# Hybrid block with attention, a state-space branch, gating and convolutional feed-forward network

A Trainium2 kernel in raw Bass, and a series of changes to it. Each change is traced through the code, then its result is given.

The kernel runs one trunk block over 528 tokens: a normalised input projection in units of 128 columns, four attention heads, a state-space branch in four rounds, gated mixing, and a feed-forward part with a three-tap convolution over 22 pairs of column blocks. Each fp32 weight tile is split into a rounded part `hi` on the scalar engine and a remainder `lo` on the vector engine, and the tensor engine sums three products of the parts in PSUM. The sync engine loads weights into two `raw` slots and moves `u`, `y` and the output, while Pool builds constants and does elementwise work. Every engine runs its own instruction stream, and counting semaphores such as `unit_done`, `xt_copied`, `cv_v` and `out_done` order all accesses to shared buffers. Buffers of different phases are laid over one another in SBUF, and the two-slot tiles `ut`, `cv`, `yo` and `yt` alternate by step.

## The inputs

The reference program's inputs, by name, type and shape:

~~~text
x: float32 [1, 512, 1024]
meta_tokens: float32 [16, 1024]
norm1_g: float32 [1, 1024]
w_in: float32 [1, 1024, 3328]
q_norm_g: float32 [1, 64]
k_norm_g: float32 [1, 64]
ssm_a_re: float32 [1, 32, 64]
ssm_a_im: float32 [1, 32, 64]
ssm_log_step: float32 [1, 32]
ssm_b_re: float32 [1, 32, 64, 16]
ssm_b_im: float32 [1, 32, 64, 16]
ssm_c_re: float32 [1, 32, 16, 64]
ssm_c_im: float32 [1, 32, 16, 64]
ssm_d: float32 [1, 32, 16]
w_glu: float32 [1, 512, 512]
b_glu: float32 [1, 512]
w_attn_proj: float32 [1, 256, 1024]
w_ssm_proj: float32 [1, 512, 1024]
w_o: float32 [1, 1024, 1024]
norm2_g: float32 [1, 1024]
w_up: float32 [1, 1024, 5632]
conv_w: float32 [1, 3, 5632]
conv_b: float32 [1, 5632]
w_down: float32 [1, 2816, 1024]
~~~

## The kernel

This version passes the check below. Parts that the changes do not touch are left out, as marked.

~~~python
from contextlib import ExitStack
import concourse.bass as bass
from concourse import mybir
F32 = mybir.dt.float32
F32R = mybir.dt.float32r
BF16 = mybir.dt.bfloat16
ALU = mybir.AluOpType
ACT = mybir.ActivationFunctionType
P = 128
D = 1024
SEQ = 512
META = 16
L = META + SEQ
LATE0 = 12
LL = L - LATE0
HL, HLL = L // 2, LL // 2
KD = D // P
HEADS, DH = 4, 64
SBW = HEADS * DH
SW = 512
GROUPS, GH, ST = 32, 16, 64
KS = SW // P
PAIRS = GROUPS // 2
FFN = 2816
KF = FFN // P
EPS = 1e-6
TT_ROWS = 88
NTT = L // TT_ROWS
T8 = 8
NC = L // T8
RP = PAIRS // 4
ROUNDS = 4
UT = 11
NEG = -1e30
TWO_PI = 6.283185307179586
# ... lines 36 to 38 left out
ROUND_MAGIC = 12582912.0
PI_BELOW = 3.1415925
A_RE_MAX = -1e-4
BC_DMAS = 6
Q_LAST = 512
GELU_A, GELU_B = 1.5957691216057308, 0.044715
# ... lines 45 to 49 left out
REGIONS = ((0, 0, 0, 12, 256), (0, 244, 1, 128, 256),
           (1, 0, 0, 256, 528), (2, 0, 1, 256, 528),
           (3, 0, 2, 256, 528), (3, 272, 3, 384, 528), (3, 416, 4, 512, 528))
BANK_COLS = (372, 272, 272, 432)
BANK_OFF = (0, 372, 644, 916)
ATT_COLS = 1348
Q_SPLIT = 256
STEPS = {4: [("norm", 0)], 5: [("prep", 0), ("norm", 1)], 7: [("state", 0)],
# ... lines 58 to 65 left out
MOVES = {2: [("u_write", 0)], 3: [("u_write", 1)], 4: [("u_write", 2), ("u_read", 0)],
# ... lines 67 to 70 left out
ROW_ARE, ROW_AIM, ROW_STEP, ROW_SKIP = 0, 32, 64, 96
COL_CW, COL_CB, COL_N1, COL_N2, COL_BG, COL_QG, COL_KG, NCOLS = 0, 132, 176, 184, 192, 196, 197, 198
def norm_of(i):
    return (True, i, U_K + i) if i < 2 else (False, i - 2, U_Q + i - 2)
def gate_of(unit):
    return unit - U_GATE if unit < U_GLU else unit - U_GATE2 + U_GLU - U_GATE
def is_gate(unit):
    return U_GATE <= unit < U_GLU or U_GATE2 <= unit < U_PROJ
def overlap(region, other):
    return max(region[3], other[3]), min(region[4], other[4])
def hybrid_trunk(nc, x, meta_tokens, norm1_g, w_in, q_norm_g, k_norm_g, ssm_a_re, ssm_a_im,
                 ssm_log_step, ssm_b_re, ssm_b_im, ssm_c_re, ssm_c_im, ssm_d, w_glu, b_glu,
                 w_attn_proj, w_ssm_proj, w_o, norm2_g, w_up, conv_w, conv_b, w_down, out):
    u_dram = nc.dram_tensor("u_dram", (SW, T8, NC), F32, kind="Internal").ap()
    y_dram = nc.dram_tensor("y_dram", (SW, T8, NC), F32, kind="Internal").ap()
    ctx = ExitStack()
    with ctx:
        def alloc(stack, name, shape, dt=F32):
            return stack.enter_context(nc.sbuf_tensor(name, shape, dt))
        def sb(name, shape, dt=F32):
            return alloc(ctx, name, shape, dt)
        def sem(name):
            return ctx.enter_context(nc.semaphore(name))
        ps = ctx.enter_context(nc.psum_tensor("ps", [P, 8, 512], F32))
# ... lines 95 to 156 left out
        early.close()
        scr = ExitStack()
        under = ExitStack()
        yT = alloc(under, "yT", [P, KS, T8, NC])
        gh = alloc(under, "gh", [P, KS, L], F32R)
        gl = alloc(under, "gl", [P, KS, L], F32R)
        soft = alloc(under, "soft", [P, ATT_COLS])
        prob = alloc(under, "prob", [P, ATT_COLS])
        under.close()
        mh = alloc(scr, "mh", [P, KD, LL], F32R)
        ml = alloc(scr, "ml", [P, KD, LL], F32R)
        pad2 = alloc(scr, "pad2", [P, 3 * KS * L + 2 * ATT_COLS - 2 * KD * LL + 16])
        sh = alloc(scr, "sh", [P, KS, L], F32R)
        sl = alloc(scr, "sl", [P, KS, L], F32R)
        gt = [alloc(scr, f"gt{i}", [P, L]) for i in range(2)]
        qz = [alloc(scr, f"qz{i}", [P, LL]) for i in range(2)]
        scr.close()
        mix.close()
        late = ExitStack()
        sqh = [alloc(late, f"sqh{i}", [P, LL]) for i in range(2)]
        acc = alloc(late, "acc", [P, LL])
        nv = alloc(late, "nv", [P, LL])
        ut = [alloc(late, f"ut{i}", [P, 2, LL]) for i in range(2)]
        cv = [alloc(late, f"cv{i}", [P, 2, SEQ]) for i in range(2)]
        ah = alloc(late, "ah", [P, KF, SEQ], F32R)
# ... lines 182 to 281 left out
        pool_link = sem("pool_link")
        def psum2(bank, width, part=slice(0, P)):
            return ps[part, bank:bank + 2, 0:width]
        def halves(ap, width):
            return ap.rearrange("p (b c) -> p b c", c=width)
        def linker(eng, link):
            count = [0]
            def wait_for(ins):
                count[0] += 1
                ins.then_inc(link, 1)
                eng.wait_ge(link, count[0])
            return wait_for
        block = ctx.enter_context(nc.Block())
        @block.sync
        def _(sp):
            def in_cols(c0):
                return w_in[0].rearrange("(k p) c -> p k c", p=P)[:, :, c0:c0 + P]
            def load(slot, parts):
                at = 0
                for src in parts:
                    n = src.shape[1] * src.shape[2]
                    sp.dma_start(raw[slot][:, at:at + n].rearrange("p (k c) -> p k c", c=src.shape[2]),
                                 src).then_inc(raw_in[slot], 16)
                    at += n
            def halved(src):
                k = src.shape[1]
                return [src[:, 0:(k + 1) // 2, :], src[:, (k + 1) // 2:k, :]]
# ... lines 309 to 328 left out
            def up_source(f, part):
                src = w_up[0].rearrange("(k p) c -> p k c", p=P)
                return halved(src[:, :, bass.ds(f * P + part * FFN, P)])
            def down_source(m, half):
                src = w_down[0].rearrange("(k p) c -> p k c", p=P)[:, half * UT:(half + 1) * UT, :]
                return halved(src[:, :, bass.ds(m * P, P)])
            sp.dma_start(xtok[0:META, 0, :], meta_tokens).then_inc(x_in[0], 16)
            sp.dma_start(xtok[META:TT_ROWS, 0, :], x[0, 0:TT_ROWS - META, :]).then_inc(x_in[0], 16)
            rest = x[0, TT_ROWS - META:SEQ, :].rearrange("(i p) d -> p i d", p=TT_ROWS)
            sp.dma_start(xtok[0:TT_ROWS, 1:3, :], rest[:, 0:2, :]).then_inc(x_in[1], 16)
            sp.dma_start(xtok[0:TT_ROWS, 3:NTT, :], rest[:, 2:NTT - 1, :]).then_inc(x_in[2], 16)
            load(0, source(0))
            load(1, source(1))
            def u_write(r):
                sp.wait_ge(drained, r + 1)
                sp.dma_start(u_dram[r * P:(r + 1) * P], uy[:, r % 2]).then_inc(u_out[r], 16)
            def u_read(r):
                sp.wait_ge(u_out[r], 16)
                if r >= 2:
                    sp.wait_ge(y_ps, r - 1)
                src = u_dram[r * P:(r + 1) * P].rearrange("(g h) j c -> j h g c", h=GH)
                for j in range(T8):
                    p0 = GH * (T8 - 1 - j)
                    sp.dma_start(uc[p0:p0 + GH, r % 2], src[j]).then_inc(u_in[r], 16)
            def toep_move(r):
                sp.wait_ge(kern_set, r + 1)
                for j in range(T8):
                    p0 = GH * (T8 - 1 - j)
                    sp.dma_start(toep[p0:p0 + GH, :, GH * j:P],
                                 kern[:, :, 0:P - GH * j]).then_inc(kern_out[r], 16)
            def y_write(r):
                sp.wait_ge(yg_set, r + 1)
                dst = y_dram[r * P:(r + 1) * P].rearrange("(g h) j c -> j h g c", h=GH)
                for j in range(T8):
                    sp.dma_start(dst[j], yg[GH * j:GH * (j + 1)]).then_inc(y_out[r], 16)
            def y_read(_):
                for r in range(ROUNDS):
                    sp.wait_ge(y_out[r], 16 * T8)
                sp.wait_ge(st_set, ROUNDS)
                sp.wait_ge(y_ps, ROUNDS)
                sp.dma_start(yT[:], y_dram.rearrange("(r p) j c -> p r j c", p=P)).then_inc(y_in, 16)
# ... lines 370 to 380 left out
            def store(m, s):
                sp.wait_ge(yt_set, m + 1)
                dst = out[0].rearrange("(t p) c -> p t c", p=P)[:, :, bass.ds(m * P, P)]
                sp.dma_start(dst, yt[s][:]).then_inc(out_done[s], 16)
            def down_load(m):
                for half in range(2):
                    sp.wait_ge(lo_ready, m * 2 + (U_DOWN - 1 + half))
                    load(half, down_source(m, half))
            down_load(0)
# ... lines 390 to 396 left out
            for s in range(2):
                sp.wait_ge(out_done[s], 16 * KD // 2)
        @block.gpsimd
        def _(pool):
# ... lines 401 to 410 left out
            link(pool.affine_select(out=ident[:], in_=ident[:], compare_op=ALU.not_equal, fill=1.0,
                                    base=0, pattern=[[-1, P]], channel_multiplier=1))
            pool.memset(ones[:], 1.0).then_inc(masks_set, 1)
            pool.wait_ge(masks_set, 1)
            link(pool.memset(blocks[:], 0.0))
            link(pool.memset(blocks[0:DH, 0:DH], 1.0))
# ... lines 417 to 438 left out
            link(pool.memset(pw[:, 0, 0, :], 1.0))
            pool.memset(pw[:, 1, 0, :], 0.0).then_inc(masks_set, 1)
            pool.wait_ge(masks_set, 2)
            def cmul(o, a, b, t):
                link(pool.tensor_tensor(o[0], a[0], b[0], ALU.mult))
                link(pool.tensor_tensor(t, a[1], b[1], ALU.mult))
                link(pool.tensor_tensor(o[0], o[0], t, ALU.subtract))
                link(pool.tensor_tensor(o[1], a[0], b[1], ALU.mult))
                link(pool.tensor_tensor(t, a[1], b[0], ALU.mult))
                link(pool.tensor_tensor(o[1], o[1], t, ALU.add))
            def both(ap):
                return ap[:, 0], ap[:, 1]
# ... lines 451 to 519 left out
            link(pool.tensor_tensor(sm[:, S_D4, :], sm[:, S_D2, :], sm[:, S_D2, :], ALU.mult))
            link(pool.tensor_tensor(sm[:, S_D2, :], sm[:, S_D4, :], sm[:, S_D4, :], ALU.mult))
            pool.tensor_copy(decay[:, :, 1:NC], sm[:, S_D2, :].unsqueeze(2)
                             .broadcast_to([P, PAIRS, NC - 1])).then_inc(rot_set, 1)
            def head_q(h):
                if h >= 2:
                    pool.wait_ge(z_ps, h - 1)
                part = slice(DH * (h % 2), DH * (h % 2) + DH)
                pool.tensor_copy(qz[h % 2][part, :], qT[part, h // 2, 0:LL]).then_inc(qz_set, 1)
                pool.wait_ge(qz_set, h + 1)
            for unit in range(U_PROJ):
                for name, i in STEPS.get(unit, []):
                    if name == "prep" and i + 1 < ROUNDS:
                        input_map(i + 1)
                    if name == "readout" and i + 1 < ROUNDS:
                        output_map(i + 1)
                    if name == "readout" and i + 1 == ROUNDS:
                        pool.wait_ge(y_ps, ROUNDS)
                        pool.wait_ge(yg_set, ROUNDS)
                        pool.wait_ge(normed, 4)
                        link(pool.memset(qz[0][DH:P, :], 0.0))
                        link(pool.memset(qz[1][0:DH, :], 0.0))
                        head_q(0)
                        head_q(1)
                    if name == "values" and i + 2 < HEADS:
                        head_q(i + 2)
                if is_gate(unit):
                    i = gate_of(unit)
                    pool.wait_ge(gate_exp, i + 1)
                    pool.tensor_scalar(gate[i], gate[i], 1.0, None, ALU.add).then_inc(gate_one, 1)
                    pool.wait_ge(gate_one, i + 1)
            for m in range(KD):
                pool.wait_ge(m_gated, m + 1)
                pool.tensor_tensor(ma[m % 2][:], ma[m % 2][:], mb[m % 2][:], ALU.add)\
                    .then_inc(m_sum, 1)
            for m in range(KD):
                pool.wait_ge(h_sq, m + 1)
                if m == 0:
                    pool.tensor_copy(acc[:], sqh[0][:]).then_inc(h_acc, 1)
                else:
                    pool.wait_ge(h_acc, m)
                    pool.tensor_tensor(acc[:], acc[:], sqh[m % 2][:], ALU.add).then_inc(h_acc, 1)
            def product(f, s):
                pool.wait_ge(silu_a, f + 1)
                pool.wait_ge(cv_v, f * 2 + 2)
                pool.tensor_tensor(cv[s][:, 1], cv[s][:, 0], cv[s][:, 1], ALU.mult)\
                    .then_inc(act_p, 1)
# ... lines 567 to 570 left out
        def _(act):
            link = linker(act, act_link)
            def split(unit, slot, n):
                act.wait_ge(raw_in[slot], (unit - slot) * 16 + 32)
                if not isinstance(unit, int) or unit >= 2:
                    act.wait_ge(unit_done, unit - 1)
                act.activation(hi[slot][:, 0:n * P], raw[slot][:, 0:n * P], ACT.Copy)\
                    .then_inc(hi_ready, 1)
            rows = [(stack[:, 1, :], conv_w[0].rearrange("j (m c) -> (j m) c", c=P)[0:P, :]),
# ... lines 580 to 585 left out
                    (stack[69:70, 2, 0:DH], k_norm_g), (stack[69:70, 2, DH:P], k_norm_g)]
            for dst, src in rows:
                act.dma_start(dst, src).then_inc(par_in, 16)
            for c, (b_in, c_in) in enumerate(((ssm_b_re, ssm_c_re), (ssm_b_im, ssm_c_im))):
                act.dma_start(braw[:, c], b_in[0].rearrange("(r g) p h -> (g p) r h", g=2))\
                    .then_inc(bc_in, 16)
                for d in range(2):
                    act.dma_start(cdup[:, c, :, d, :],
                                  c_in[0].rearrange("(t g) h p -> (g h) t p", g=8)).then_inc(bc_in, 16)
            act.preload_act_table_set("natural_log_exp_and_others")
            for i in range(NTT):
                if i in (0, 1, 3):
                    act.wait_ge(x_in[(i + 1) // 2], 32 if i == 0 else 16)
                rows = slice(0, TT_ROWS)
                act.activation(ps[rows, 6:8, :], halves(xtok[rows, i, :], 512), ACT.Square,
                               accum_out=ssx[rows, 0, i:i + 1]).then_inc(ss_x, 1)
                act.wait_ge(ss_x, i + 1)
            act.wait_ge(rx_ready, 1)
            link(act.activation(ssx[rows, 1, :], ssx[rows, 0, :], ACT.Ln))
            act.activation(ssx[rows, 1, :], ssx[rows, 1, :], ACT.Exp, scale=-0.5).then_inc(ss_x, 1)
            act.wait_ge(rb_ps, 1)
            act.activation(halves(rb[:], HL), psum2(6, HL), ACT.Copy).then_inc(rb_set, 1)
            for k in range(KD):
                act.wait_ge(xt_ps, k + 1)
                act.activation(halves(hT[:, k], HL), psum2(4 + 2 * (k % 2), HL), ACT.Copy)\
                    .then_inc(xt_copied, 1)
                act.wait_ge(xn_set, k + 1)
                act.activation(xh[:, k], qT[:, k % 2], ACT.Copy).then_inc(xh_set, 1)
                if k == 1:
                    split(0, 0, KD)
                if k == 3:
                    split(1, 1, KD)
# ... lines 618 to 629 left out
            def norm(i):
                is_k, t, _ = norm_of(i)
                w = L if is_k else LL
                act.wait_ge(ss_v, i + 1)
                link(act.activation(ta[:, 0:w], tb[:, 0:w], ACT.Ln))
                act.activation(ta[:, 0:w], ta[:, 0:w], ACT.Exp, scale=-0.5).then_inc(rs_a, 1)
            def prep(r):
                act.wait_ge(g_t, r + 1)
                for c in range(2):
                    ins = act.activation(win[:, c], ps[:, 4 + c, :], ACT.Copy)
                ins.then_inc(win_set, 1)
            def readout(r):
                act.wait_ge(y_ps, r + 1)
                act.wait_ge(normed, 4 if r else 2)
                if r:
                    act.wait_ge(yg_set, r)
                act.activation(halves(ta, HL), psum2(6, HL), ACT.Square).then_inc(y_sq, 1)
                act.wait_ge(y_arg, r + 1)
                act.activation(ta, ta, ACT.Exp, scale=-1.0).then_inc(y_sq, 1)
# ... lines 649 to 658 left out
            def suffix(h):
                act.wait_ge(suf_ps, h + 1)
                act.wait_ge(soft_set, h + 1)
                for b in range(4):
                    ins = act.activation(prob[:, BANK_OFF[b]:BANK_OFF[b] + BANK_COLS[b]],
                                         ps[:, 4 + b, 0:BANK_COLS[b]], ACT.Exp)
                ins.then_inc(prob_set, 1)
            def values(h):
                act.wait_ge(av_ps, h + 1)
                part = slice(DH * (h % 2), DH * (h % 2) + DH)
                act.activation(atth[part, h // 2, 0:Q_SPLIT - LATE0],
                               ps[part, 4, 0:Q_SPLIT - LATE0], ACT.Copy)
                act.activation(atth[part, h // 2, Q_SPLIT - LATE0:LL], ps[part, 5, 0:L - Q_SPLIT],
                               ACT.Copy).then_inc(ath_set, 1)
            def gelu(i):
                if i == 0:
                    act.wait_ge(y_in, 16)
                for r in (2 * i, 2 * i + 1):
                    act.activation(gh[:, r].rearrange("p (c j) -> p c j", j=T8),
                                   yT[:, r].rearrange("p j c -> p c j"), ACT.Copy)\
                        .then_inc(gh_set, 1)
            steps = {"norm": norm, "prep": prep, "readout": readout, "scores": scores,
                     "suffix": suffix, "values": values, "gelu": gelu}
            def evacuate(unit):
# ... lines 683 to 710 left out
                else:
# ... lines 712 to 718 left out
                    for mm in range(2):
                        m = 2 * (unit - U_GLU) + mm
                        act.wait_ge(glu_val, m + 1)
                        act.activation(sh[:, m], gt[mm][:], ACT.Copy).then_inc(sh_set, 1)
            def tiles_of(unit):
                return 6 if U_PROJ <= unit < U_WO else KD
# ... lines 725 to 735 left out
            for m in range(KD):
# ... lines 737 to 739 left out
                if m >= 2:
                    act.wait_ge(h_acc, m - 1)
                act.activation(sqh[m % 2][:], hT[:, m, LATE0:L], ACT.Square).then_inc(h_sq, 1)
                act.activation(xh[:, m, 0:LL], hT[:, m, LATE0:L], ACT.Copy,
                               scale=cols[:, COL_N2 + m:COL_N2 + m + 1]).then_inc(zh_set, 1)
            act.wait_ge(ss2_v, 1)
            link(act.activation(rb[:, 0:LL], nv[:], ACT.Ln))
            act.activation(rb[:, 0:LL], rb[:, 0:LL], ACT.Exp, scale=-0.5).then_inc(r2_a, 1)
            act.preload_act_table_set("silu_and_others")
            def cast_product(f, s):
                act.wait_ge(act_p, f + 1)
                act.activation(ah[:, bass.ds(f, 1), :].rearrange("p a c -> p (a c)"), cv[s][:, 1],
                               ACT.Copy).then_inc(ah_set, 1)
            def up(f, s, tiles=KD):
                for part in range(2):
# ... lines 755 to 759 left out
                    act.activation(cv[s][:, part], ut[s][:, part, 2:2 + SEQ], ACT.Identity,
                                   bias=cols[:, bass.ds(m + COL_CB, 1)],
                                   scale=cols[:, bass.ds(m + COL_CW, 1)]).then_inc(cv_a, 1)
                if not (isinstance(f, int) and f < 1):
                    cast_product(f - 1, 1 - s)
                act.wait_ge(cv_v, f * 2 + 1)
                act.activation(cv[s][:, 0], cv[s][:, 0], ACT.Silu).then_inc(silu_a, 1)
            up(0, 0)
            up(1, 1)
            with act.Fori(1, KF // 2 - 1) as ff:
                for s in range(2):
                    up(ff * 2 + s, s)
            up(KF - 2, 0)
            up(KF - 1, 1, UT)
            cast_product(KF - 1, 1)
            def turned(m, s, stored):
                act.wait_ge(yt_ps, m + 1)
                if not isinstance(stored, int) or stored:
                    act.wait_ge(out_done[s], 16 * stored)
                act.activation(yt[s][:], ps[:, 4 + s, :].rearrange("p (t c) -> p t c", c=P),
                               ACT.Copy).then_inc(yt_set, 1)
            def down(m, stored, s):
                for half in range(2):
                    split(m * 2 + (U_DOWN + 2 + half), half, UT)
                turned(m - 1, s, stored)
            for half in range(2):
                split(U_DOWN + 2 + half, half, UT)
            down(1, 0, 0)
            down(2, 0, 1)
            with act.Fori(1, KD // 2 - 1) as mm:
                for s in range(2):
                    down(mm * 2 + (1 + s), mm, s)
            for s in range(2):
                turned(KD - 2 + s, s, KD // 2 - 1)
        @block.vector
        def _(dve):
            link = linker(dve, dve_link)
            def split(unit, slot, n):
                dve.wait_ge(hi_ready, unit + 1)
                dve.tensor_tensor(lo[slot][:, 0:n * P], raw[slot][:, 0:n * P],
                                  hi[slot][:, 0:n * P].bitcast(F32), ALU.subtract)\
                   .then_inc(lo_ready, 1)
            def newton(r, v, t, factor=1.0):
                link(dve.tensor_tensor(t, r, r, ALU.mult))
                link(dve.tensor_tensor(t, t, v, ALU.mult))
                link(dve.tensor_scalar(t, t, -0.5 * factor, 1.5 * factor, ALU.mult, ALU.add))
                return dve.tensor_tensor(r, r, t, ALU.mult)
            dve.wait_ge(stk_in, 64)
            sr = slice(ROW_STEP, ROW_STEP + PAIRS)
            dve.tensor_copy(stack[sr, 0, :].rearrange("r (g p) -> r g p", g=2),
                            lst[sr].unsqueeze(2).broadcast_to([PAIRS, 2, ST]))\
               .then_inc(stack_full, 1)
            rows = slice(0, TT_ROWS)
            v, r, t = (ssx[rows, i, :] for i in (0, 1, 2))
            diag = vt[rows].rearrange("p a b -> p (a b)")[:, 0:NTT * TT_ROWS]
            dve.wait_ge(ss_x, NTT)
            dve.tensor_scalar(v, v, 1.0 / D, EPS, ALU.mult, ALU.add).then_inc(rx_ready, 1)
            dve.wait_ge(ss_x, NTT + 1)
            dve.wait_ge(masks_set, 1)
            link(newton(r, v, t))
            dve.tensor_tensor(diag.rearrange("p (i c) -> p i c", c=TT_ROWS),
                              ident[rows, 0:TT_ROWS].unsqueeze(1)
                              .broadcast_to([TT_ROWS, NTT, TT_ROWS]),
                              r.unsqueeze(2).broadcast_to([TT_ROWS, NTT, TT_ROWS]), ALU.mult)\
               .then_inc(rx_ready, 1)
            dve.wait_ge(cols_t, 1)
            link(dve.tensor_copy(colc[:], ps[:, 0, 0:P]))
            link(dve.tensor_copy(cols[:], ps[:, 0, P:P + NCOLS]))
            dve.tensor_scalar(nbglu[:], cols[:, COL_BG:COL_BG + KS], -1.0, None, ALU.mult)\
               .then_inc(cols_set, 1)
            dve.wait_ge(cols_t, 2)
# ... lines 831 to 834 left out
                    ins = dve.tensor_scalar(ct[part, c], src[part, :, g, :], 1.0 - 2.0 * c, None,
                                            ALU.mult)
            ins.then_inc(ct_set, 1)
            def x_lo(k):
                dve.wait_ge(xh_set, k + 1)
                dve.tensor_tensor(xl[:, k], qT[:, k % 2], xh[:, k].bitcast(F32), ALU.subtract)\
                   .then_inc(x_ready, 1)
            dve.wait_ge(rb_set, 1)
            for k in range(KD):
                dve.wait_ge(xt_copied, k + 1)
                if k >= 2:
                    dve.wait_ge(x_ready, k - 1)
                dve.scalar_tensor_tensor(qT[:, k % 2], hT[:, k], cols[:, COL_N1 + k:COL_N1 + k + 1],
                                         rb[:], ALU.mult, ALU.mult).then_inc(xn_set, 1)
                if k:
                    x_lo(k - 1)
                if k == 2:
                    split(0, 0, KD)
                if k == 4:
                    split(1, 1, KD)
            x_lo(KD - 1)
            def s(i):
                return sm[:, i, :]
            def tt(o, a, b, op):
                link(dve.tensor_tensor(s(o), s(a), s(b), op))
# ... lines 860 to 882 left out
            link(dve.tensor_scalar(s(S_COS), s(S_T1), -2.0, 1.0, ALU.mult, ALU.add))
            dve.wait_ge(masks_set, 2)
            link(dve.tensor_tensor(pw[:, 0, 1, :], s(S_MAG), s(S_COS), ALU.mult))
            link(dve.tensor_tensor(pw[:, 1, 1, :], s(S_MAG), s(S_SIN), ALU.mult))
# ... lines 887 to 895 left out
            def norm(i):
                is_k, tile, _ = norm_of(i)
                w = HL if is_k else HLL
                dst = (kT if is_k else qT)[:, tile, 0:2 * w]
                g = cols[:, (COL_KG if is_k else COL_QG):][:, 0:1]
                dve.wait_ge(ss_ps, i + 1)
                dve.tensor_scalar(halves(tb[:, 0:2 * w], w), psum2(4, w), 1.0 / DH, EPS, ALU.mult,
                                  ALU.add).then_inc(ss_v, 1)
                dve.wait_ge(rs_a, i + 1)
                link(newton(ta[:, 0:2 * w], tb[:, 0:2 * w], sq[i][:, 0:2 * w],
                            1.0 if is_k else DH ** -0.5))
                dve.scalar_tensor_tensor(dst, dst, g, ta[:, 0:2 * w], ALU.mult, ALU.mult)\
                   .then_inc(normed, 1)
            def prep(r):
                dve.wait_ge(k_ps, r + 1)
                if r:
                    dve.wait_ge(kern_out[r - 1], 16 * T8)
                link(dve.tensor_copy(kern[:].rearrange("h (g b) c -> h b g c", b=2),
                                     ps[0:GH, 6:8, :].rearrange("h b (g c) -> h b g c", c=P)))
                dve.tensor_tensor(kern[:, :, 0:GH], kern[:, :, 0:GH],
                                  skip_i[:, 2 * RP * r:2 * RP * (r + 1), :], ALU.add)\
                   .then_inc(kern_set, 1)
            def state(r):
                pr = slice(r * RP, (r + 1) * RP)
                cos, sin = rot[:, 0, pr, :], rot[:, 1, pr, :]
                re, im = (ps[:, 4 + c, 0:RP * NC].rearrange("p (r c) -> p r c", c=NC)
                          for c in range(2))
# ... lines 923 to 940 left out
                def forward(c, op):
                    for g in range(2):
                        part = slice(ST * g, ST * g + ST)
                        ins = dve.tensor_tensor(xst[part, c, g, :, 1:NC], m[0][part, :, 0:NC - 1],
                                                m[2][part, :, 0:NC - 1], op)
                    return ins
# ... lines 947 to 972 left out
            def values(h):
                dve.wait_ge(ath_set, h + 1)
                part = slice(DH * (h % 2), DH * (h % 2) + DH)
                for b, a, e in ((4, 0, Q_SPLIT - LATE0), (5, Q_SPLIT - LATE0, LL)):
                    ins = dve.tensor_tensor(attl[part, h // 2, a:e], ps[part, b, 0:e - a],
                                            atth[part, h // 2, a:e].bitcast(F32), ALU.subtract)
                ins.then_inc(atl_set, 1)
            def token_order(ap):
                return ap.rearrange("p j c -> p c j")
            def by_chunk(ap):
                return ap.rearrange("p (c j) -> p c j", j=T8)
            def gelu(i):
                for r in (2 * i, 2 * i + 1):
                    dve.wait_ge(gh_set, r + 1)
                    dve.tensor_tensor(by_chunk(gl[:, r]), token_order(yT[:, r]),
                                      by_chunk(gh[:, r]).bitcast(F32), ALU.subtract)\
                       .then_inc(gl_set, 1)
# ... lines 990 to 1001 left out
            def open_gate(i):
                dve.wait_ge(gate_one, i + 1)
                dve.reciprocal(gate[i], gate[i]).then_inc(gate_set, 1)
            steps = {"norm": norm, "prep": prep, "state": state, "readout": readout,
                     "scores": scores, "values": values, "gelu": gelu}
            def tiles_of(unit):
                return 6 if U_PROJ <= unit < U_WO else KD
# ... lines 1009 to 1018 left out
            def mixed_lo(m):
                dve.wait_ge(mh_set, m + 1)
                dve.tensor_tensor(ml[:, m], ma[m % 2][:], mh[:, m].bitcast(F32), ALU.subtract)\
                   .then_inc(ml_set, 1)
            dve.wait_ge(gate_set, 2 * KD)
            for m in range(KD):
                unit = U_PROJ + m
                split(unit + 2, unit % 2, tiles_of(unit + 2))
                dve.wait_ge(unit_done, unit + 1)
                if m >= 2:
                    dve.wait_ge(m_sum, m - 1)
                    dve.wait_ge(ml_set, m - 1)
                b = 4 * (m % 2)
                dve.tensor_tensor(halves(ma[m % 2][:], HLL), psum2(b, HLL), halves(gate[m], HLL),
                                  ALU.mult)
                dve.tensor_tensor(halves(mb[m % 2][:], HLL), psum2(b + 2, HLL),
                                  halves(gate[KD + m], HLL), ALU.mult).then_inc(m_gated, 1)
                if m:
                    mixed_lo(m - 1)
            mixed_lo(KD - 1)
            def z_lo(m):
                dve.wait_ge(zh_set, m + 1)
                dve.scalar_tensor_tensor(xl[:, m, 0:LL], hT[:, m, LATE0:L],
                                         cols[:, COL_N2 + m:COL_N2 + m + 1],
                                         xh[:, m, 0:LL].bitcast(F32), ALU.mult, ALU.subtract)\
                   .then_inc(z_ready, 1)
            for m in range(KD):
# ... lines 1046 to 1048 left out
                dve.tensor_tensor(halves(hT[:, m, LATE0:L], HLL), psum2(2 * (m % 2), HLL),
                                  halves(hT[:, m, LATE0:L], HLL), ALU.add).then_inc(h_set, 1)
                if m:
                    z_lo(m - 1)
# ... lines 1053 to 1056 left out
            dve.wait_ge(r2_a, 1)
            newton(rb[:, 0:LL], nv[:], sqh[0][:]).then_inc(r2_set, 1)
            dve.wait_ge(r2_set, 1)
            def product_lo(f, s_):
                dve.wait_ge(ah_set, f + 1)
                at = bass.ds(f, 1)
                dve.tensor_tensor(al[:, at, :].rearrange("p a c -> p (a c)"), cv[s_][:, 1],
                                  ah[:, at, :].bitcast(F32).rearrange("p a c -> p (a c)"),
                                  ALU.subtract).then_inc(al_set, 1)
            def up(f, s_, tiles=KD):
                for part in range(2):
                    split(f * 2 + (U_UP + 2 + part), part, tiles)
                    dve.wait_ge(unit_done, f * 2 + (U_UP + 1 + part))
                    if part == 0 and not (isinstance(f, int) and f < 2):
                        dve.wait_ge(cv_v, f * 2 - 2)
                    dve.tensor_tensor(halves(ut[s_][:, part], HLL), psum2(4 * s_ + 2 * part, HLL),
                                      halves(rb[:, 0:LL], HLL), ALU.mult).then_inc(up_v, 1)
                if not (isinstance(f, int) and f < 1):
                    product_lo(f - 1, 1 - s_)
                for tap in (1, 2):
                    for part in range(2):
                        if tap == 1:
                            dve.wait_ge(cv_a, f * 2 + (part + 1))
                        else:
                            dve.wait_ge(cv_mid, f * 2 + (part + 1))
                        w = cols[:, bass.ds(f + (COL_CW + (2 * tap + part) * KF), 1)]
                        dve.scalar_tensor_tensor(cv[s_][:, part],
                                                 ut[s_][:, part, 2 + tap:2 + tap + SEQ], w,
                                                 cv[s_][:, part], ALU.mult, ALU.add)\
                           .then_inc(cv_mid if tap == 1 else cv_v, 1)
            up(0, 0)
            up(1, 1)
# ... lines 1089 to 1093 left out
            product_lo(KF - 1, 1)
            def down(m, s_):
                for half in range(2):
                    if not isinstance(m, int) or m < KD - 1:
                        split(m * 2 + (U_DOWN + 2 + half), half, UT)
                dve.wait_ge(unit_done, m * 2 + (U_DOWN + 2))
                if not (isinstance(m, int) and m < 2):
                    dve.wait_ge(yt_ps, m - 1)
                dve.tensor_tensor(yo[s_][:], ps[:, s_, :],
                                  hT[:, bass.ds(m, 1), META:L].rearrange("p a c -> p (a c)"),
                                  ALU.add).then_inc(y_add, 1)
# ... lines 1105 to 1112 left out
        def _(pe):
            def three(outs, weights, acts, start, stop):
                for i, (w, a) in enumerate(((0, 0), (0, 1), (1, 0))):
                    for c, o in enumerate(outs):
                        ins = pe.matmul(o, weights[w], acts(a, c), start=start and i == 0,
                                        stop=stop and i == 2)
                return ins
            def wtile(slot, i, n=1):
                return [w[slot][:, i * P:(i + n) * P] for w in (hi, lo)]
            def product(slot, tile0, count, bank, width, pair, col0, ready=None, first=0,
# ... lines 1123 to 1132 left out
                return ins
            pe.wait_ge(masks_set, 1)
            pe.wait_ge(stack_full, 1)
            pe.wait_ge(stk_in, 64)
# ... lines 1137 to 1148 left out
            pe.wait_ge(rx_ready, 2)
            rows = slice(0, TT_ROWS)
            diag = vt[rows].rearrange("p a b -> p (a b)")
            for c in range(2):
                ins = pe.matmul(ps[:, 6 + c, 0:HL], ones[rows, :], diag[:, c * HL:(c + 1) * HL],
                                start=True, stop=True)
            ins.then_inc(rb_ps, 1)
            for k in range(KD):
                if k == 1:
                    pe.wait_ge(rb_set, 1)
                if k >= 2:
                    pe.wait_ge(xt_copied, k - 1)
                b = 4 + 2 * (k % 2)
                for i in range(NTT):
                    c0 = (i % 3) * TT_ROWS
                    ins = pe.transpose(ps[:, b + i // 3, c0:c0 + TT_ROWS],
                                       xtok[rows, i, k * P:(k + 1) * P], ident[rows, rows])
                ins.then_inc(xt_ps, 1)
            def norm(i):
                is_k, t, unit = norm_of(i)
                w = HL if is_k else HLL
                pe.wait_ge(sq_ready, i + 1)
                for c in range(2):
                    ins = pe.matmul(ps[:, 4 + c, 0:w], blocks[:], sq[i][:, c * w:(c + 1) * w],
                                    start=True, stop=True)
                ins.then_inc(ss_ps, 1)
            def prep(r):
# ... lines 1176 to 1216 left out
            def scores(h):
                pe.wait_ge(qz_set, h + 1)
                for bank in range(4):
                    mine = [g for g in REGIONS if g[0] == bank]
                    for n, (_, c0, kb, q0, q1) in enumerate(mine):
# ... lines 1222 to 1225 left out
                        if kb == 4:
                            ins = pe.matmul(ps[:, 4 + bank, c0:c0 + META], ident_bf[:],
                                            mask_last[:], start=False, stop=True,
                                            skip_group_check=True)
                        elif q0 < KEY0[kb] + P:
                            n_ = KEY0[kb] + P - q0
                            ins = pe.matmul(ps[:, 4 + bank, c0:c0 + n_], ident_bf[:],
                                            mask[:, P - n_:P], start=False, stop=True,
                                            skip_group_check=True)
                ins.then_inc(z_ps, 1)
            def soft_cols(region, q0, q1):
                a = BANK_OFF[region[0]] + region[1] + q0 - region[3]
                return soft[:, a:a + q1 - q0]
            def suffix(h):
                pe.wait_ge(soft_set, h + 1)
                for g in REGIONS:
                    ins = pe.matmul(ps[:, 4 + g[0], g[1]:g[1] + g[4] - g[3]], negtri[:],
                                    soft_cols(g, g[3], g[4]), start=False, stop=True,
                                    skip_group_check=True)
                    for later in REGIONS:
                        q0, q1 = overlap(g, later)
                        if later[2] > g[2] and q0 < q1:
                            o = g[1] + q0 - g[3]
                            ins = pe.matmul(ps[:, 4 + g[0], o:o + q1 - q0], negones[:],
                                            soft_cols(later, q0, q1), start=False, stop=True,
                                            skip_group_check=True)
                ins.then_inc(suf_ps, 1)
            def values(h):
                pe.wait_ge(prob_set, h + 1)
                part = slice(DH * (h % 2), DH * (h % 2) + DH)
                for low, bank, origin in ((True, 4, LATE0), (False, 5, Q_SPLIT)):
                    mine = [g for g in REGIONS if (g[4] == Q_SPLIT) == low]
                    for n, g in enumerate(mine):
# ... lines 1259 to 1290 left out
            def left(unit):
                if unit < U_GATE:
                    return drained, unit + 1
                if is_gate(unit):
                    return gate_exp, gate_of(unit) + 1
                return glu_exp, 2 * (unit - U_GLU) + 2
            for unit in range(U_PROJ):
# ... lines 1298 to 1309 left out
                if glu:
                    pe.wait_ge(gl_set, KS)
                    for mm in range(2):
                        ins = product(slot, mm, KS, 2 * mm, HL, (gh, gl), 0, stride=2)
# ... lines 1314 to 1331 left out
            for m in range(KD):
# ... lines 1333 to 1342 left out
                if m == 0:
                    pe.wait_ge(sl_set, KS)
                product(unit % 2, 2, KS, b + 2, HLL, (sh, sl), LATE0).then_inc(unit_done, 1)
            for m in range(KD):
                unit = U_WO + m
# ... lines 1348 to 1352 left out
                product(unit % 2, 0, KD, 2 * (m % 2), HLL, (mh, ml), 0,
                        ready=ml_set if m == 0 else None).then_inc(unit_done, 1)
            def up_unit(f, s, part, ready=None):
                pe.wait_ge(lo_ready, f * 2 + (U_UP + 1 + part))
                if not (isinstance(f, int) and f < 2):
                    pe.wait_ge(up_v, f * 2 + (part - 3))
                product(part, 0, KD, 4 * s + 2 * part, HLL, (xh, xl), 0, ready=ready)\
                    .then_inc(unit_done, 1)
# ... lines 1361 to 1376 left out
            def turn(m, s):
                pe.wait_ge(y_add, m + 1)
                if not (isinstance(m, int) and m < 2):
                    pe.wait_ge(yt_set, m - 1)
                for t in range(4):
                    ins = pe.transpose(ps[:, 4 + s, t * P:(t + 1) * P], yo[s][:, t * P:(t + 1) * P],
                                       ident[:])
                ins.then_inc(yt_ps, 1)
            def down(m, s):
                if isinstance(m, int) and m < 2:
                    pe.wait_ge(up_v, 2 * KF)
                else:
                    pe.wait_ge(y_add, m - 1)
                for half in range(2):
                    pe.wait_ge(lo_ready, m * 2 + (U_DOWN + 1 + half))
                    for i in range(UT):
                        k = half * UT + i
                        if isinstance(m, int) and m == 0:
                            pe.wait_ge(al_set, k + 1)
                        ins = three([ps[:, s, :]], wtile(half, i),
                                    lambda a, c: (ah, al)[a][:, k, :], k == 0, k == KF - 1)
                    ins.then_inc(unit_done, 1)
                    if half == 0 and not (isinstance(m, int) and m == 0):
                        turn(m - 1, 1 - s)
# ... lines 1401 to 1406 left out
_INS = ["x", "meta_tokens", "norm1_g", "w_in", "q_norm_g", "k_norm_g", "ssm_a_re", "ssm_a_im",
        "ssm_log_step", "ssm_b_re", "ssm_b_im", "ssm_c_re", "ssm_c_im", "ssm_d", "w_glu", "b_glu",
        "w_attn_proj", "w_ssm_proj", "w_o", "norm2_g", "w_up", "conv_w", "conv_b", "w_down"]
def kernel(**inputs):
# ... lines 1411 to 1416 left out
    for name in _INS:
        a = _np.ascontiguousarray(inputs[name])
        arrays[f"in_{name}_dram"] = a
        args.append(nc.dram_tensor(f"in_{name}_dram", a.shape, _mybir.dt.from_np(a.dtype),
                                   kind="ExternalInput").ap())
    args.append(nc.dram_tensor("out_0_dram", (1, SEQ, D), F32, kind="ExternalOutput").ap())
# ... lines 1423 to 1425 left out
~~~

## The check

Each version is built for the chip and then run in the instruction-level simulator with its race detector on. The run must end, and the outputs must be finite and agree with the reference within bounds. A version can fail by a data race (a PSUM bank conflict among them), a semaphore race, a deadlock, NaN or inf, wrong values, a read of memory that it has not written, or a refusal by the build. The simulator fills memory that was never written with NaN and refuses most reads of bytes that still belong to an earlier tile.

## Change 1, to the kernel above

~~~diff
--- before.py
+++ after.py
@@ -1067,8 +1067,6 @@
                 for part in range(2):
                     split(f * 2 + (U_UP + 2 + part), part, tiles)
                     dve.wait_ge(unit_done, f * 2 + (U_UP + 1 + part))
-                    if part == 0 and not (isinstance(f, int) and f < 2):
-                        dve.wait_ge(cv_v, f * 2 - 2)
                     dve.tensor_tensor(halves(ut[s_][:, part], HLL), psum2(4 * s_ + 2 * part, HLL),
                                       halves(rb[:, 0:LL], HLL), ALU.mult).then_inc(up_v, 1)
                 if not (isinstance(f, int) and f < 1):
@@ -1158,6 +1156,7 @@
                     pe.wait_ge(rb_set, 1)
                 if k >= 2:
                     pe.wait_ge(xt_copied, k - 1)
+                    pe.wait_ge(xn_set, k - 1)
                 b = 4 + 2 * (k % 2)
                 for i in range(NTT):
                     c0 = (i % 3) * TT_ROWS
~~~

The change removes the vector engine's `cv_v` wait before `up` writes `ut`, and adds a tensor engine wait on `xn_set` before the transposes of `xtok`. Two things are to be checked: whether all reads of `ut[s_]` two steps back finish before it is rewritten, and whether `xn_set` reaches `k - 1` without needing the transposes held behind that wait.

In `up(f, s_)` the vector engine rewrites `ut[s_]`, last read in step f-2 by the scalar engine's `ACT.Identity` and by the vector engine's taps 1 and 2. Tap 1 of step f-2 waits on `cv_a` up to 2f-2, so both scalar reads are over. Step f-1 calls `product_lo` for f-2, which waits for `ah_set` at f-1. That increment follows `cast_product`, which waits for `act_p` at f-1, and Pool's `product` raises that only after `pool.wait_ge(cv_v, f * 2 + 2)`, here 2f-2. Step f-1 has issued no tap yet, so these are the tap-2 completions of steps 0 to f-2, the very count the removed wait asked for.

For `pe.wait_ge(xn_set, k - 1)`, the last increment comes from vector pass k-2. That pass needs `xt_copied` at k-1, whose scalar copy needs `xt_ps` at k-1, raised by the transposes of pass k-2. Its `x_ready` wait for k-3 is fed by `x_lo(k-4)`, behind `xh_set` from scalar pass k-4. The interleaved `split` calls wait on `raw_in` and `hi_ready`, which no transpose signals. Every index lies below k, so no circle closes.

Verdict: it passes the check.

Result: the version passed the check.

## Change 2, on top of change 1

~~~diff
--- before.py
+++ after.py
@@ -774,23 +774,23 @@
             cast_product(KF - 1, 1)
             def turned(m, s, stored):
                 act.wait_ge(yt_ps, m + 1)
-                if not isinstance(stored, int) or stored:
-                    act.wait_ge(out_done[s], 16 * stored)
+                act.wait_ge(out_done[s], 16 * stored)
                 act.activation(yt[s][:], ps[:, 4 + s, :].rearrange("p (t c) -> p t c", c=P),
                                ACT.Copy).then_inc(yt_set, 1)
-            def down(m, stored, s):
+            def down(m, s, mm):
                 for half in range(2):
-                    split(m * 2 + (U_DOWN + 2 + half), half, UT)
-                turned(m - 1, s, stored)
-            for half in range(2):
-                split(U_DOWN + 2 + half, half, UT)
-            down(1, 0, 0)
-            down(2, 0, 1)
+                    if not isinstance(m, int) or m < KD - 1:
+                        split(m * 2 + (U_DOWN + 2 + half), half, UT)
+                if not isinstance(m, int) or m:
+                    turned(m - 1, 1 - s, mm + (s - 1))
+            down(0, 0, 0)
+            down(1, 1, 0)
             with act.Fori(1, KD // 2 - 1) as mm:
                 for s in range(2):
-                    down(mm * 2 + (1 + s), mm, s)
+                    down(mm * 2 + s, s, mm)
             for s in range(2):
-                turned(KD - 2 + s, s, KD // 2 - 1)
+                down(KD - 2 + s, s, KD // 2 - 1)
+            turned(KD - 1, 1, KD // 2 - 1)
         @block.vector
         def _(dve):
             link = linker(dve, dve_link)
@@ -1156,7 +1156,6 @@
                     pe.wait_ge(rb_set, 1)
                 if k >= 2:
                     pe.wait_ge(xt_copied, k - 1)
-                    pe.wait_ge(xn_set, k - 1)
                 b = 4 + 2 * (k % 2)
                 for i in range(NTT):
                     c0 = (i % 3) * TT_ROWS
~~~

The change regroups the scalar engine's `down` and `turned` calls, makes the `out_done` wait unconditional, and drops the tensor engine's `xn_set` wait before the transposes. Two things are to be checked: whether each `split` and `turned` keeps its unit, slot and `out_done` threshold, and whether `xt_copied` alone covers every read of the PSUM banks that the transposes overwrite.

`down(0, 0, 0)` issues the splits of m = 0 and no `turned`; `down(1, 1, 0)` splits m = 1 and calls `turned` with (0, 0, 0). The loop runs mm = 1 and 2: it splits 2mm, calls `turned` with (2mm-1, 1, mm-1), splits 2mm+1, and calls it with (2mm, 0, mm). The tail splits m = 6, then calls (5, 1, 2), (6, 0, 3) and (7, 1, 3). So m = 0 to 6 keep units `m * 2 + (U_DOWN + 2 + half)` in slot `half`, and each `turned` keeps slot m % 2 and threshold 16 times m // 2, in the old interleaving. For m = 0 and 1 the threshold is 0, which is met at once.

Transposes of pass k write banks 4 and 5 or 6 and 7, filled before in pass k-2. `xt_copied` at k-1 means scalar copies 0 to k-2 have completed. The vector operation behind `xn_set` names `qT`, `hT`, `cols` and `rb`, never `ps`. The earlier read of banks 6 and 7 into `rb` signals `rb_set`, awaited at `k == 1`. The remaining waits cover these PSUM reads.

Verdict: it passes the check.

Result: the version passed the check.

## Change 3, on top of change 2

~~~diff
--- before.py
+++ after.py
@@ -597,9 +597,9 @@
                 if i in (0, 1, 3):
                     act.wait_ge(x_in[(i + 1) // 2], 32 if i == 0 else 16)
                 rows = slice(0, TT_ROWS)
-                act.activation(ps[rows, 6:8, :], halves(xtok[rows, i, :], 512), ACT.Square,
-                               accum_out=ssx[rows, 0, i:i + 1]).then_inc(ss_x, 1)
-                act.wait_ge(ss_x, i + 1)
+                ins = act.activation(ps[rows, 6:8, :], halves(xtok[rows, i, :], 512), ACT.Square,
+                                     accum_out=ssx[rows, 0, i:i + 1])
+            ins.then_inc(ss_x, 1)
             act.wait_ge(rx_ready, 1)
             link(act.activation(ssx[rows, 1, :], ssx[rows, 0, :], ACT.Ln))
             act.activation(ssx[rows, 1, :], ssx[rows, 1, :], ACT.Exp, scale=-0.5).then_inc(ss_x, 1)
@@ -812,10 +812,9 @@
             rows = slice(0, TT_ROWS)
             v, r, t = (ssx[rows, i, :] for i in (0, 1, 2))
             diag = vt[rows].rearrange("p a b -> p (a b)")[:, 0:NTT * TT_ROWS]
-            dve.wait_ge(ss_x, NTT)
+            dve.wait_ge(ss_x, 1)
             dve.tensor_scalar(v, v, 1.0 / D, EPS, ALU.mult, ALU.add).then_inc(rx_ready, 1)
-            dve.wait_ge(ss_x, NTT + 1)
-            dve.wait_ge(masks_set, 1)
+            dve.wait_ge(ss_x, 2)
             link(newton(r, v, t))
             dve.tensor_tensor(diag.rearrange("p (i c) -> p i c", c=TT_ROWS),
                               ident[rows, 0:TT_ROWS].unsqueeze(1)
@@ -841,11 +840,12 @@
                    .then_inc(x_ready, 1)
             dve.wait_ge(rb_set, 1)
             for k in range(KD):
-                dve.wait_ge(xt_copied, k + 1)
+                dve.wait_ge(xt_ps, k + 1)
                 if k >= 2:
                     dve.wait_ge(x_ready, k - 1)
-                dve.scalar_tensor_tensor(qT[:, k % 2], hT[:, k], cols[:, COL_N1 + k:COL_N1 + k + 1],
-                                         rb[:], ALU.mult, ALU.mult).then_inc(xn_set, 1)
+                dve.scalar_tensor_tensor(halves(qT[:, k % 2], HL), psum2(4 + 2 * (k % 2), HL),
+                                         cols[:, COL_N1 + k:COL_N1 + k + 1], halves(rb[:], HL),
+                                         ALU.mult, ALU.mult).then_inc(xn_set, 1)
                 if k:
                     x_lo(k - 1)
                 if k == 2:
@@ -910,7 +910,7 @@
                 dve.wait_ge(k_ps, r + 1)
                 if r:
                     dve.wait_ge(kern_out[r - 1], 16 * T8)
-                link(dve.tensor_copy(kern[:].rearrange("h (g b) c -> h b g c", b=2),
+                link(dve.tensor_copy(kern[:].rearrange("h (b g) c -> h b g c", b=2),
                                      ps[0:GH, 6:8, :].rearrange("h b (g c) -> h b g c", c=P)))
                 dve.tensor_tensor(kern[:, :, 0:GH], kern[:, :, 0:GH],
                                   skip_i[:, 2 * RP * r:2 * RP * (r + 1), :], ALU.add)\
@@ -1067,6 +1067,8 @@
                 for part in range(2):
                     split(f * 2 + (U_UP + 2 + part), part, tiles)
                     dve.wait_ge(unit_done, f * 2 + (U_UP + 1 + part))
+                    if part == 0 and not (isinstance(f, int) and f < 2):
+                        dve.wait_ge(cv_v, f * 2 - 2)
                     dve.tensor_tensor(halves(ut[s_][:, part], HLL), psum2(4 * s_ + 2 * part, HLL),
                                       halves(rb[:, 0:LL], HLL), ALU.mult).then_inc(up_v, 1)
                 if not (isinstance(f, int) and f < 1):
~~~

The change signals `ss_x` once for all squares, drops a `masks_set` wait, computes `qT` from PSUM instead of `hT`, reorders groups in `kern`, and restores a `cv_v` wait. Two things are to be checked: whether the vector engine's reads of `ident` and PSUM banks 4 to 7 are ordered against those buffers' writers, and whether `kern` keeps the group order that `skip_i` and `toep` assume.

The deleted `dve.wait_ge(masks_set, 1)` tied the `diag` product's read of `ident` to Pool's `affine_select`; `ss_x` at 2 counts scalar work only. The new `qT` line reads banks 4 to 7, yet before rewriting them two passes later the tensor engine waits on `xt_copied`, which the scalar copy signals, not this read. In `kern`, bank b, group g moves from slot 2g+b to 4b+g while the `skip_i` slice stays, so six of eight slots change. These are faults too, but all follow `ss_x`.

The first break comes before `ss_x` rises. All `NTT` = 6 squares write the same `ps[rows, 6:8, :]`. The version it starts from waited for `ss_x` at i+1 after each; now only the sixth carries an increment. Square 1 is preceded by a wait on `x_in[1]`, a load, so nothing holds it until square 0 completes, and the Trainium skill's ScalarE page says back-to-back ACTIVATEs overlap. Two writes of the same bytes are unordered: a data race at i = 1. The sums go to separate `ssx` columns, so the bytes in conflict are the squares in `ps`, not the sums.

Verdict: it fails with a data race.

Result: the version failed with a data race.

~~~text
RaceCondition: Single-core race (core 0)
WRITE(ps) without proper synchronization with prior op WRITE(ps) which is Activation instruction #17, but this WRITE is only synchronized with Activation instructions through #0.
Prior Instruction I-1308 : ACT Activation wait:S[x_in0]>=32 out=[dt.float32@ps_set+3072:[[4096, 88], [1, 1024]], dt.float32@ssx_set:[[24, 88], [1, 1]]] in=[dt.float32@xtok_set:[[6144, 88], [1, 1024]], 0, 1, 0] func=ActivationFunctionType.Square 
Current Instruction I-1310 : ACT Activation wait:S[x_in1]>=16 out=[dt.float32@ps_set+3072:[[4096, 88], [1, 1024]], dt.float32@ssx_set+1:[[24, 88], [1, 1]]] in=[dt.float32@xtok_set+1024:[[6144, 88], [1, 1024]], 0, 1, 0] func=ActivationFunctionType.Square 
~~~

## Change 4, on top of change 2

~~~diff
--- before.py
+++ after.py
@@ -1067,6 +1067,8 @@
                 for part in range(2):
                     split(f * 2 + (U_UP + 2 + part), part, tiles)
                     dve.wait_ge(unit_done, f * 2 + (U_UP + 1 + part))
+                    if part == 0 and not (isinstance(f, int) and f < 2):
+                        dve.wait_ge(cv_v, f * 2 - 2)
                     dve.tensor_tensor(halves(ut[s_][:, part], HLL), psum2(4 * s_ + 2 * part, HLL),
                                       halves(rb[:, 0:LL], HLL), ALU.mult).then_inc(up_v, 1)
                 if not (isinstance(f, int) and f < 1):
~~~

The change makes the vector engine wait on `cv_v` in `up`, from the third step on, before it writes the first part of `ut[s_]`. Two things are to be checked: whether `cv_v` can reach `f * 2 - 2` from work issued before that wait, and whether the reads of both parts of `ut[s_]` by both engines are finished before each rewrite.

With `KF` = 22, the wait is met at f = 2 to 21 and asks for 2f-2, from 2 up to 40. Each `up` raises `cv_v` twice, once per part in tap 2, so steps 0 to f-2 supply 2f-2 increments, all queued on the vector engine ahead of the wait. Their own waits on `cv_a` and `cv_mid` were passed before the queue reached this line. Step f-1 also ran `product_lo` for f-2, whose `ah_set` wait follows Pool's wait for `cv_v` at 2f-2. The count is therefore already there, and nothing behind the new wait is needed.

The scalar engine reads each part of `ut[s_]` once and signals `cv_a`; tap 1 of step f-2 waits for that up to 2f-2. Tap 2 waits for tap 1 through `cv_mid`, then signals `cv_v`. The count 2f-2 includes tap 2 of part 1. The wait stands at `part == 0`, ahead of the writes of both parts, so reads of both by both engines are finished. Steps 0 and 1 skip it and fill the two tiles for the first time.

Verdict: it passes the check.

Result: the version passed the check.
